# A change to a kernel

A Trainium2 kernel in Tile. Each change is traced through the code before it is run; then its result is given, and at the end why.

## The inputs

From the reference program:

~~~python
D_MODEL = 1024
BATCH = 1
SEQ = 1024
DEPTH = 1
DSA_PATTERNS = ((128, 1), (512, 4), (2048, 16))
DSA_GROUPS = 3
DSA_HEADS = 8
DSA_HEAD_DIM = 64
DSA_WIDTH = DSA_HEADS * DSA_HEAD_DIM
DSA_BLOCK = 128
ROPE_THETA = 10000.0
GDN_HEADS = 8
GDN_KEY_DIM = 64
GDN_VAL_DIM = 64
GDN_K_WIDTH = GDN_HEADS * GDN_KEY_DIM
GDN_V_WIDTH = GDN_HEADS * GDN_VAL_DIM
GDN_CONV = 4
GDN_CHUNK = 64
NORM_EPS = 1e-6
IN_SIZES = (
    DSA_GROUPS * 3 * DSA_WIDTH,
    DSA_WIDTH,
    2 * GDN_K_WIDTH + GDN_V_WIDTH,
    GDN_V_WIDTH,
    GDN_HEADS,
    GDN_HEADS,
    D_MODEL,
    D_MODEL,
)
IN_WIDTH = sum(IN_SIZES)
kernel_name = 'hybrid_dilated_attn_gated_deltanet_block'
_drawn_inputs = setup_inputs
def setup_inputs(seed: int = 0) -> dict:
    key = jax.random.key(seed)
    ks = jax.random.split(key, 12)
    f32 = jnp.float32
    x = jax.random.normal(ks[0], (BATCH, SEQ, D_MODEL), f32)
    norm_w = 1.0 + 0.05 * jax.random.normal(ks[1], (DEPTH, D_MODEL), f32)
    w_in = jax.random.normal(ks[2], (DEPTH, D_MODEL, IN_WIDTH), f32) * D_MODEL ** -0.5
    conv_w = jax.random.normal(ks[3], (DEPTH, GDN_CONV, 2 * GDN_K_WIDTH + GDN_V_WIDTH), f32) * GDN_CONV ** -0.5
    a_log = jnp.log(jax.random.uniform(ks[4], (DEPTH, GDN_HEADS), f32, 1.0, 16.0))
    dt_bias = 0.5 * jax.random.normal(ks[5], (DEPTH, GDN_HEADS), f32)
    gdn_norm_w = 1.0 + 0.05 * jax.random.normal(ks[6], (DEPTH, GDN_VAL_DIM), f32)
    w_up_a = jax.random.normal(ks[7], (DEPTH, DSA_WIDTH, D_MODEL), f32) * DSA_WIDTH ** -0.5
    w_up_b = jax.random.normal(ks[8], (DEPTH, GDN_V_WIDTH, D_MODEL), f32) * GDN_V_WIDTH ** -0.5
    w_out = jax.random.normal(ks[9], (DEPTH, D_MODEL, D_MODEL), f32) * D_MODEL ** -0.5
    final_norm_w = 1.0 + 0.05 * jax.random.normal(ks[10], (D_MODEL,), f32)
    return {'x': x, 'norm_w': norm_w, 'w_in': w_in, 'conv_w': conv_w, 'a_log': a_log,
            'dt_bias': dt_bias, 'gdn_norm_w': gdn_norm_w, 'w_up_a': w_up_a, 'w_up_b': w_up_b,
            'w_out': w_out, 'final_norm_w': final_norm_w}
def setup_inputs(seed=0):
    import zlib
    import numpy as np
    out = dict(_drawn_inputs(seed))
    spreads = {}
    factors = {'gdn_norm_w': 3.654}
    for name, (base, spread) in spreads.items():
        noise = np.random.default_rng([zlib.crc32(name.encode()), seed]).standard_normal(out[name].shape)
        drawn = base * np.exp(spread * noise) if base else spread * noise
        out[name] = jnp.asarray(drawn.astype(out[name].dtype))
    for name, factor in factors.items():
        out[name] = (out[name] * factor).astype(out[name].dtype)
    return out
~~~

## The kernel

This version passes the check below. Parts that the changes do not touch are left out, as marked.

~~~python
from contextlib import ExitStack
from itertools import zip_longest
import numpy as np
import concourse.bass as bass
import concourse.tile as tile
from concourse import mybir
from concourse._compat import with_exitstack
F32 = mybir.dt.float32
F16 = mybir.dt.float16
BF16 = mybir.dt.bfloat16
AF = mybir.ActivationFunctionType
ALU = mybir.AluOpType
AX = mybir.AxisListType
PSUM = bass.MemoryType.PSUM
S = 1024
# ... lines 16 to 31 left out
RUNS7 = 28
SEVENS = ([att_unit(g, hs, w) for g in (1, 0) for hs in range(2) for w in range(2)]
          + [U_GATE + i for i in (0, 6, 7)] + [U_Z + i for i in range(4)])
SOLVE_LATER = 1500
ATT_LEAD = 4
ATT_PACE = (2, 2, 1)
ATT_PACE_LAST = (2, 1, 1)
V_LAG = 14
K_LAG = 4
Q_LAG = 10
PACE = (4, 2, 2)
OB_LAG = 12
ZS = 1
SCAN_LEAD = 6
# ... lines 46 to 52 stand in the diff
def hybrid_block(ctx: ExitStack, tc: tile.TileContext, A):
    nc = tc.nc
    V, SC, PE, GP = nc.vector, nc.scalar, nc.tensor, nc.gpsimd
    def STT(out, in0, scalar, in1, op0, op1, eng=None):
        (eng or V).scalar_tensor_tensor(out, in0, scalar, in1, op0=op0, op1=op1)
    def TT(out, in0, in1, op, eng=None):
        (eng or V).tensor_tensor(out, in0, in1, op)
    ctx.enter_context(tc.manual_schedule(engines={nc.tensor.engine}))
    base = ctx.enter_context(tc.tile_pool(name="base", bufs=1))
    ps = ctx.enter_context(tc.tile_pool(name="ps", bufs=1, space=PSUM))
    def bank(tag, bufs):
        return ps.tile([128, 512], F32, name=f"ps_{tag}", tag=tag, bufs=bufs)
    start = [ctx.enter_context(ExitStack()) for _ in range(2)]
    wst = ctx.enter_context(tc.tile_pool(name="wst", bufs=1))
    sp = start[0].enter_context(tc.tile_pool(name="start", bufs=1))
# ... lines 68 to 71 left out
    def load_xt(t, c):
        cs = slice(512 * c, 512 * c + 512)
# ... lines 74 to 86 left out
    ident = part(128)
# ... lines 88 to 102 left out
    V.memset(epsc, EPS)
    onec = base.tile([128, 1], F32, name="onec")
    V.memset(onec, 1.0)
    h_hi = base.tile([128, KT, S], F16, name="h_hi", tag="h_hi")
    h_lo = base.tile([128, KT, S], F16, name="h_lo", tag="h_lo")
    nw16 = base.tile([128, KT], F32, name="nw16")
    V.tensor_scalar(nw16, normw, H_SCALE, None, op0=ALU.mult)
# ... lines 110 to 116 left out
    def load_w(src, c, n=256, eng=None):
        st = wst.tile([128, 4, n], F32, name="wstage", tag="wstage", bufs=2)
        (eng or nc.gpsimd).dma_start(out=st, in_=src[:, 4 * c:4 * c + 4])
# ... lines 120 to 128 left out
    def mm3_steps(out, w, mov, ks=range(KT), first=True, last=True):
# ... lines 130 to 132 left out
        for i, k in enumerate(ks):
            PE.matmul(out, lhsT=wh(k), rhs=mh(k), start=first and i == 0, stop=False, skip_group_check=True)
            PE.matmul(out, lhsT=wh(k), rhs=ml(k), start=False, stop=False, skip_group_check=True)
            last_pe[0] = PE.matmul(out, lhsT=wl(k), rhs=mh(k), start=False, stop=last and i == len(ks) - 1,
                                   skip_group_check=True).ins.name
            yield
    def mm3(*a, **kw):
        for _ in mm3_steps(*a, **kw):
            pass
    def proj(w, ct, hf, out):
        hi, lo = w
        p = bank("mm", 3)
        cs, ts = slice(ct * 128, ct * 128 + 128), slice(hf * 512, hf * 512 + 512)
        n = 0
        for _ in mm3_steps(p, (lambda k: hi[:, k, cs], lambda k: lo[:, k, cs]),
# ... lines 148 to 151 left out
            yield
    class Feed:
        def __init__(self):
            self.units, self.done, self.cur, self.late, self.now = [], set(), None, [], 0
        def add(self, name, src, gen):
            self.units.append((name, src, gen))
        def later(self, n, fn):
            self.late.append((self.now + n, fn))
        def ahead(self, i, left):
            if i < len(self.units):
                src = self.units[i][1]
                steps = [src.load] + [lambda n=n: src.split(n) for n in range(src.SPLITS)]
                busy = isinstance(self.units[i - 1][1], Seven)
                for at, fn in zip(src.AFTER_SEVEN if busy else src.AFTER, steps):
                    if (RUNS7 if busy else RUNS) - left >= at:
# ... lines 167 to 173 left out
        def step(self):
            if self.cur is None:
                if len(self.done) == len(self.units):
                    return False
                _, src, gen = self.units[len(self.done)]
                for n in range(src.SPLITS):
                    src.split(n)
                self.cur, self.left = gen(src.blocks), src.RUNS
            self.ahead(len(self.done) + 1, self.left)
            next(self.cur)
            self.left -= 1
            if self.left == 0:
                assert next(self.cur, "end") == "end"
                self.done.add(self.units[len(self.done)][0])
# ... lines 188 to 190 left out
        def tick(self, n, limit=None):
            for _ in range(n):
# ... lines 193 to 207 left out
    class Normal:
        SPLITS, RUNS, AFTER, AFTER_SEVEN = 2, RUNS, (0, 8, 14), (1, 18, 21)
        def __init__(self, src):
            self.src, self.blocks, self.st, self.split_done = src, [], None, 0
        def load(self):
            if self.st is None:
                with tc.high_priority():
                    self.st = [load_w(self.src, c) for c in range(2)]
# ... lines 216 to 224 left out
    class Seven:
        SPLITS, RUNS, AFTER, AFTER_SEVEN = 4, RUNS7, (0, 20, 27), (1, 14, 20, 26)
        PAIRS = (("11", "11+21"), ("11+21+22", "12"), ("21+22", "22"), ("11+12+21+22",))
        def __init__(self, unit):
            self.src, self.blocks, self.part, self.split_done = A["w7"][SEVENS.index(unit)], [], {}, 0
        def load(self):
            if self.part:
                return
            with tc.high_priority():
                for n in range(2):
                    st = wst.tile([128, 4, 256], F32, name="wstage", tag="wstage", bufs=2)
                    st = st.rearrange("p a b -> p (a b)").rearrange("p (s n) -> p s n", n=512)
                    nc.gpsimd.dma_start(out=st, in_=self.src[:, 2 * n:2 * n + 2])
                    for j in range(2):
                        self.part["11 21 22 12".split()[2 * n + j]] = st[:, j]
        def split(self, n):
# ... lines 241 to 245 left out
            for b, name in enumerate(self.PAIRS[n]):
                if name not in self.part:
# ... lines 248 to 250 left out
                    in_turn(V.tensor_tensor(self.part[name], self.part[x], self.part[y], ALU.add))
# ... lines 252 to 258 left out
    def by_token(g):
        def product(n, w, p, first):
            for i in range(4):
                def rows(x):
                    if g == 0:
                        return lambda k: x(k)[:, 128 * i:128 * i + 128]
                    return lambda k: x(k).rearrange("p (n r) -> p r n", r=4)[:, i]
                for _ in mm3_steps(p[:, 128 * i:128 * i + 128], [rows(x) for x in mov7[n]],
                                   [lambda k, x=x: x[:, k] for x in w], ks=range(4), first=first and i == 0):
                    pass
                yield
        return product
    def seven_products(blocks, out, product=by_channel):
        x, q = bank("mm", 3), bank("mm", 3)
        def step(n, p, fn, first=False):
            for i, _ in enumerate(product(n, blocks[n], p, first)):
                if i == 3:
                    fn()
                yield
        def copy(dst, src):
            with tc.high_priority():
                SC.copy(dst, src)
        y, rest = [], []
        def seed_y():
            y.append(bank("mm", 3))
# ... lines 284 to 287 left out
        yield from step(0, x, seed_y, True)
        yield from step(1, q, keep, True)
        yield from step(2, x, lambda: copy(q, x))
# ... lines 291 to 302 left out
    def add_squares(i, acc, c):
        eng = GP
        for k in (4 * c, 4 * c + 2):
            dst = acc if k == 0 else sp.tile([128, 2, 256], F32, name="sq", tag="sq", bufs=2)
# ... lines 307 to 341 left out
            junk = sp.tile([128, 2, 256], F32, name="sq", tag="sq", bufs=2).rearrange("p a b -> p (a b)")
            SC.activation(junk, xt[:, t, 512 * c:512 * c + 512], AF.Square, accum_out=ss[:, 2 * t + c:2 * t + c + 1])
        s0, s1 = ss[:, 2 * t:2 * t + 1], ss[:, 2 * t + 1:2 * t + 2]
        SC.activation(s0, s0, AF.Identity, bias=epsc, scale=1.0 / D)
        SC.activation(s1, s1, AF.Sqrt, bias=s0, scale=1.0 / D)
# ... lines 347 to 362 left out
    def rows_product(ps_, w, t, c):
        ts = slice(t * 128, t * 128 + 128)
        for a, b in ((0, h_hi), (0, h_lo), (1, h_hi)):
            for ct in range(2):
                for k in range(4 * c, 4 * c + 4):
                    PE.matmul(ps_[ct][:, ts], lhsT=w[a][:, k, ct * 128:ct * 128 + 128], rhs=b[:, k, ts],
                              start=(a == 0 and b is h_hi and t == 0 and k == 0), stop=(a == 1 and k == KT - 1),
                              skip_group_check=True)
    src = [A["w"][att_unit(2, 0, i)] for i in range(2)]
# ... lines 372 to 468 left out
    def rope_evict(p, ct, offset=None, rest=None):
        with tc.high_priority(offset=offset):
# ... lines 471 to 476 left out
    def rope_half(g, pt, hf, ab, offset=0):
        d = DIL[g]
        ts = slice(hf * 512, hf * 512 + 512)
        with tc.high_priority(offset=offset):
            cos, sin = tabs[:, 0, ts], tabs[:, 1, ts]
            for n, (u, v, op) in (("A", (0, 1, ALU.subtract)), ("B", (1, 0, ALU.add))):
# ... lines 483 to 488 left out
                ov = o.rearrange("p (n r) -> p r n", r=d)
                nn = 512 // d
                dst = [pt[n + x].rearrange("p (r n) -> p r n", r=d)[:, :, hf * nn:hf * nn + nn]
# ... lines 492 to 504 left out
    def rope_unit(g, tiles, what):
        def start():
            pt = rope_tiles()
# ... lines 508 to 529 left out
        for pt, banks in zip(pts, qk):
# ... lines 531 to 539 left out
        for pt, banks in zip(pts, ab):
            rope_half(g, pt, 1, [rope_evict(p, ct) for ct, p in enumerate(banks)])
        for pt, pc in zip(pts, pieces):
# ... lines 543 to 597 left out
    def att_run(g, hs, ts, pace):
# ... lines 599 to 611 left out
        def scores(s):
# ... lines 613 to 619 left out
            psc = bank("S", 2)
            ks = slice(kb[0] * 128, kb[0] * 128 + 128 * nk)
            qs = slice(j * 128, j * 128 + 128)
            for u in range(2):
                hd = 2 * u + par
                out = psc[:, u * 256:u * 256 + 128 * nk]
                PE.matmul(out, lhsT=Qh[:, hd, qs], rhs=K[:, hd, ks], start=(u == 0), stop=False,
                          skip_group_check=True)
                PE.matmul(out, lhsT=Ql[:, hd, qs], rhs=K[:, hd, ks], start=False, stop=True,
                          skip_group_check=True)
            P = ap.tile([128, 2, 256], F32, name="sm", tag="sm", bufs=2)
            Ps[s] = P
            for u in range(2):
                hd = 2 * u + par
                with tc.high_priority():
                    V.tensor_tensor_reduce(P[:, u, :128 * nk], psc[:, u * 256:u * 256 + 128 * nk], mask,
                                           -cexp, -NEG, ALU.add, ALU.min, accum_out=osb[:, 256 + hd:257 + hd])
# ... lines 637 to 640 left out
        def turn(s):
            nk = len(blocks(steps[s][0]))
            P = Ps.pop(s)
            pt = bank("G", 2)
            for u in range(2):
                for i in range(nk):
                    c = (u * nk + i) * 128
                    PE.transpose(pt[:, c:c + 128], P[:, u, i * 128:i * 128 + 128], ident)
# ... lines 649 to 651 left out
            with tc.high_priority():
                SC.copy(th[:, :n], pt[:, :n])
                TT(tl[:, :n], pt[:, :n], th[:, :n], ALU.subtract)
            ths[s] = th, tl
        def values(s):
# ... lines 657 to 660 left out
            if par == 0:
                pos[j] = bank("O", 1)
            po = pos[j]
            for u in range(2):
                hd = 2 * u + par
                out = po[:, hd * 64:hd * 64 + 64]
                vs = slice(hd * 64, hd * 64 + 64)
                for i, b in enumerate(kb):
                    c = slice((u * nk + i) * 128, (u * nk + i) * 128 + 128)
                    PE.matmul(out, lhsT=th[:, c], rhs=Vh[:, b, vs], start=(hd == 0 and i == 0), stop=False,
                              skip_group_check=True)
                    PE.matmul(out, lhsT=th[:, c], rhs=Vl[:, b, vs], start=False, stop=False,
                              skip_group_check=True)
                    PE.matmul(out, lhsT=tl[:, c], rhs=Vh[:, b, vs], start=False, stop=(i == nk - 1),
                              skip_group_check=True)
# ... lines 676 to 678 left out
            SC.copy(osb[:, :256], po[:, :256])
            if g == 1:
                dst = dram[g, hs].rearrange("(n r) c -> r n c", r=4)[j // 2, 128 * (j % 2):128 * (j % 2) + 128]
                nc.scalar.dma_start(out=dst, in_=osb)
# ... lines 683 to 687 left out
        for s in range(n + 2):
            if s < n:
                scores(s)
                yield pace[0]
            if 0 <= s - 1 < n:
                turn(s - 1)
                yield pace[1] + (s >= n)
            if 0 <= s - 2 < n:
                values(s - 2)
                yield pace[2] + 2 * (s > n)
    def combine(hs, j, osb):
        rows = slice(j * 128, j * 128 + 128)
        og = ap.tile([128, 2, 264], F32, name="og", tag="og", bufs=OG)
        for i, g in enumerate((1, 2)):
            nc.sync.dma_start(out=og[:, i], in_=dram[g, hs][rows])
        md = ap.tile([128, 3, 8], F32, name="md", tag="md", bufs=2)
        V.tensor_copy(md[:, 0], osb[:, 256:264])
        V.tensor_copy(md[:, 1:3], og[:, :, 256:264])
# ... lines 706 to 711 left out
        SC.activation(f, sml, AF.Exp, scale=-1.0)
        TT(sml, f, md[:, :, 4:8], ALU.mult)
        TT(mx[:, 1], sml[:, 0], sml[:, 1], ALU.add)
        TT(mx[:, 1], mx[:, 1], sml[:, 2], ALU.add)
        V.reciprocal(mx[:, 2], mx[:, 1])
        STT(f, f, 1.0 / H_SCALE, mx[:, 2:3].to_broadcast([128, 3, 4]), ALU.mult, ALU.mult)
        def hv(x):
            return x.rearrange("p (h v) -> p h v", v=64)
        for i, src in ((1, og[:, 0, :256]), (2, og[:, 1, :256]), (0, osb[:, :256])):
            TT(hv(src), hv(src), f[:, i, :, None].to_broadcast([128, 4, 64]), ALU.mult)
        acc = osb[:, :256]
        TT(acc, acc, og[:, 0, :256], ALU.add)
        TT(acc, acc, og[:, 1, :256], ALU.add)
        def turn_out():
            pt = bank("G", 2)
            for c in range(2):
                PE.transpose(pt[:, c * 128:c * 128 + 128], acc[:, c * 128:c * 128 + 128], ident)
            SC.copy(acc, pt[:, :256])
            nc.scalar.dma_start(out=oa_d[2 * hs:2 * hs + 2, :, rows].rearrange("c p i -> p c i"),
# ... lines 731 to 740 left out
    def gate_unit(i, out):
        br, u = ("a", i) if i < 4 else ("b", i - 4)
        def gen7(w):
# ... lines 744 to 746 left out
            yield from seven_products(w, take)
        def gen(w):
            for c in range(2):
                for hf in range(2):
# ... lines 751 to 753 left out
                    yield from proj(w, c, hf, take)
        add_unit(("gate", i), U_GATE + i, gen, gen7)
    def gate_spill(br, dt, hf, p, rest=None):
        if (br, dt) not in gsp:
            gsp[br, dt] = tc.dram_tile([128, S], F32, name=f"gsp{br}{dt}")
# ... lines 759 to 762 left out
        SC.activation(t, p, AF.Tanh, scale=0.5 * P_SCALE)
# ... lines 764 to 768 left out
    def sums_of_h(k):
        x = {}
        for i in range(2):
            for j in range(2):
                x[i, j] = rp.tile([128, 512], F32, name="hx", tag=f"rt{j + 1}" if i == 0 else "ro", bufs=1 if i == 0 else 2)
                ts = slice(512 * j, 512 * j + 512)
                in_turn(V.tensor_tensor(x[i, j], h_hi[:, 4 * i + k, ts], h_lo[:, 4 * i + k, ts], ALU.add))
# ... lines 776 to 791 left out
    for s in sets:
        if s != sets[0]:
            for what, n in enumerate("qk"):
# ... lines 795 to 800 left out
    for s, nxt in zip(sets, sets[1:]):
# ... lines 802 to 807 left out
        names = [n for n, _, _ in feed.units]
        left = sum(u.RUNS for _, u, _ in feed.units[len(feed.done):names.index(("v",) + nxt) + 1])
# ... lines 810 to 814 left out
    kp = ctx.enter_context(tc.tile_pool(name="keys", bufs=1))
    kT = [kp.tile([128, 16, 64], F32, name=f"kT{c}", tag="kT", bufs=4) for c in range(4)]
# ... lines 817 to 819 left out
    def conv_unit(hb, what, dst_of, then=None):
        def gen(w):
            for c in range(2):
                cidx = 4 * what + 2 * hb + c
                dst = dst_of(c)
                last = []
                for hf in range(2):
                    def take(p):
                        with tc.high_priority():
                            xc = pp_.tile([128, 515], F32, name="xc", tag="xc", bufs=2)
                            if hf == 0:
                                V.memset(xc[:, 0:3], 0.0)
                            else:
                                V.tensor_copy(xc[:, 0:3], last[0][:, 512:515])
# ... lines 834 to 836 left out
                            for j in (2, 1, 0):
                                STT(a, xc[:, j:j + 512], cw[:, cidx, j:j + 1], a, ALU.mult, ALU.add)
                            th = pp_.tile([128, 512], F32, name="cth", tag="cth", bufs=1)
                            SC.activation(th, a, AF.Tanh)
                            if hb == 0:
                                STT(dst[:, 8 * hf:8 * hf + 8].rearrange("p c i -> p (c i)"), th, 1.0, a,
                                    ALU.add, ALU.mult)
                            else:
                                dv = dst[:, 8 * hf:8 * hf + 8].rearrange("p (t c) i -> p t c i", c=2)
                                tv, av = [x.rearrange("p (t c i) -> p t c i", c=2, i=64) for x in (th, a)]
                                for b in range(2):
                                    STT(dv[:, :, b], tv[:, :, 1 - b], 1.0, av[:, :, 1 - b], ALU.add, ALU.mult)
                        last.append(xc)
                        if hf == 1 and then:
                            then(c, dst)
                    yield from proj(w, c, hf, take)
        feed.add(("gdn", hb, what), Normal(A["w"][gdn_unit(hb, what)]), gen)
    def by_chunk(dst, x, hbs=(0, 1)):
        for hb in hbs:
# ... lines 856 to 861 stand in the diff
    gate_unit(2, gate_spill)
    ba = pp_.tile([128, 8, 16], F32, name="ba")
    pba = bank("O", 1)
    for t in range(8):
        tk = slice(t * 128, t * 128 + 128)
        for k in range(KT):
            PE.matmul(pba[:, t * 32:t * 32 + 32], lhsT=h_hi[:, k, tk], rhs=wbas[:, k], start=(t == 0 and k == 0),
                      stop=False, skip_group_check=True)
            PE.matmul(pba[:, t * 32:t * 32 + 16], lhsT=h_lo[:, k, tk], rhs=wbas[:, k, 0:16], start=False,
                      stop=(k == KT - 1), skip_group_check=True)
        feed.tick(1)
    pv = pba[:, :256].rearrange("p (t c) -> p t c", c=32)
    SC.activation(ba, pv[:, :, 16:32], AF.Copy, scale=P_SCALE)
    STT(ba, pv[:, :, 0:16], P_SCALE, ba, ALU.mult, ALU.add)
# ... lines 876 to 879 left out
    V.tensor_scalar(beta, beta, 1.0, None, op0=ALU.add)
    V.reciprocal(beta, beta)
    TT(gg, ba[:, :, 8:16], dtb[:, None, :].to_broadcast([128, 8, 8]), ALU.add)
    STT(tmpa, gg, -1.0, gg, ALU.mult, ALU.max)
    SC.activation(tmpa, tmpa, AF.Exp, scale=-1.0)
    SC.activation(tmpa, tmpa, AF.Ln, bias=onec)
    STT(gg, gg, 0.0, tmpa, ALU.max, ALU.add)
# ... lines 887 to 889 left out
    eG = kp.tile([128, 8, 8], F32, name="eG")
    eGs = kp.tile([128, 8, 2, 4], F32, name="eGs")
# ... lines 892 to 894 left out
    pg = bank("G", 2)
    gx = pp_.tile([128, 8, 2, 8], F32, name="gx")
    for c2 in range(2):
        V.tensor_scalar(gx[:, :, c2], gg, half_ind[:, c2:c2 + 1], None, op0=ALU.mult)
    for h2 in range(2):
        PE.matmul(pg[64 * h2:64 * h2 + 64, 128:192], lhsT=ones[:, 0:64],
                  rhs=gx.rearrange("p t c (q e) -> p (t c) q e", e=2)[:, :, :, h2],
                  start=True, stop=True, skip_group_check=True)
    hi4 = bg[:, :, :, 4:8]
    for b in range(2):
        PE.matmul(pg[64 * b:64 * b + 64, 192:256], lhsT=ident[:, 64 - 64 * b:128 - 64 * b], rhs=hi4,
                  start=False, stop=True, skip_group_check=True)
    SC.copy(hi4, pg[:, 192:256].rearrange("p (a t h) -> p a t h", a=2, t=8))
    ggf = gg.rearrange("p t h -> p (t h)")
# ... lines 909 to 915 stand in the diff
    feed.run(att_run(*sets[-1], tiles[sets[-1]], ATT_PACE_LAST))
    feed.flush()
    att.close()
    gs_ = ctx.enter_context(ExitStack())
    gs = gs_.enter_context(tc.tile_pool(name="gsmall", bufs=1, side="right"))
    gctx = ctx.enter_context(ExitStack())
    gp = gctx.enter_context(tc.tile_pool(name="gdn", bufs=1, side="right"))
    p2_ = pctx.enter_context(tc.tile_pool(name="gpre2", bufs=1))
    def bc(x, n):
        return x[..., None].to_broadcast(list(x.shape) + [n])
    E, MT = [], []
    for hb in range(2):
        E.append(gp.tile([128, 8, 2, 2, 64], F32, name=f"E{hb}"))
        MT.append(gp.tile([128, 8, 2, 2, 64], F32, name=f"MT{hb}"))
    qT = [gp.tile([128, 16, 64], F32, name=f"qT{c}") for c in range(4)]
    Sb = gs.tile([128, 4, 64], F32, name="Sb")
    GP.memset(Sb, 0.0)
# ... lines 933 to 937 left out
    rq = gs.tile([128, 8, 8], F32, name="rq")
# ... lines 939 to 941 left out
    rqs = gs.tile([128, 8, 2, 4], F32, name="rqs")
    bgks = gs.tile([128, 8, 2, 4], F32, name="bgks")
    def rnorm(dst, ssum, post):
        SC.activation(ssum, ssum, AF.Sqrt, bias=epsc)
        V.reciprocal(dst, ssum)
        if post != 1.0:
            V.tensor_scalar(dst, dst, post, None, op0=ALU.mult)
    def heads_h2(x):
        return x.rearrange("p t (q e) -> p t e q", e=2)
    def decay(hb):
        gh = heads_h2(gg[:, :, 4 * hb:4 * hb + 4])
        for t in range(8):
# ... lines 954 to 957 left out
            p = bank("G", 2)
            PE.matmul(p[:, :256], lhsT=later, rhs=gm.rearrange("p a b c -> p (a b c)"), start=True, stop=False)
            PE.matmul(p[:, :256], lhsT=ident_b, rhs=hide_b[:, None, :].to_broadcast([128, 4, 64]),
# ... lines 961 to 965 left out
    def spill_keys(hb, t0, p):
        hs = slice(4 * hb, 4 * hb + 4)
# ... lines 968 to 973 left out
    def sumsq(hb, src, dst, take=None):
        for t0 in range(0, 8, 2):
            p = bank("S", 2)
            for t in (0, 1):
                for c in range(2):
                    o = (2 * t + c) * 128
                    PE.transpose(p[:, o:o + 128],
                                 src[2 * hb + c][:, 2 * (t0 + t):2 * (t0 + t) + 2].rearrange("p c i -> p (c i)"), ident)
            if take:
                take(hb, t0, p)
            with tc.high_priority():
                SC.activation(p, p, AF.Square)
                V.tensor_reduce(dst[:, t0:t0 + 2], p.rearrange("p (t h c) -> p t h c", t=2, c=64), AX.X, ALU.add)
            feed.tick(2)
    def pairs(hb, src, dst):
        for t0 in (0, 4):
            ps2 = [bank("G", 2), bank("G", 2)]
            for tt in range(4):
                for c in range(2):
                    for h2, c2 in ((0, 0), (1, 1), (0, 1), (1, 0)):
                        rows = slice(64 * h2, 64 * h2 + 64)
                        ch = 2 * (t0 + tt) + c2
                        o = (tt * 2 + c) * 64
                        PE.matmul(ps2[h2][64 * c2:64 * c2 + 64, o:o + 64], lhsT=kT[2 * hb + c][rows, ch],
                                  rhs=src[2 * hb + c][rows, ch], start=(tt == 0 and c == 0), stop=True,
                                  skip_group_check=True)
            for h2 in range(2):
                fl = lambda x: x[:, t0:t0 + 4, h2].rearrange("p t q i -> p t (q i)")
                with tc.high_priority():
                    TT(fl(dst), ps2[h2].rearrange("p (t m) -> p t m", t=4), fl(E[hb]), ALU.mult)
            feed.tick(4)
    def keys_side(hb):
        hsl = slice(4 * hb, 4 * hb + 4)
# ... lines 1007 to 1009 left out
        TT(bgk[:, :, hsl], brk[:, :, hsl], eG[:, :, hsl], ALU.mult)
        by_chunk(bgks, bgk, (hb,))
        by_chunk(rks, rk, (hb,))
        pack = p2_.tile([128, 2, 8, 4], F32, name="pack", tag="pack", bufs=2)
        packs.append(pack[:, 0].rearrange("p t h -> p (t h)"))
        for i, x in enumerate((brk, rk)):
            V.tensor_copy(pack[:, i].rearrange("p t (e q) -> p t e q", e=2), heads_h2(x[:, :, hsl]))
# ... lines 1017 to 1023 left out
        pp = bank("G", 2)
        PE.transpose(pp[0:64, 0:128], pack.rearrange("p a t h -> p (a t h)"), ident)
# ... lines 1026 to 1034 left out
    def solve(hb, m_d, bsc):
# ... lines 1036 to 1039 left out
        X = p2_.tile([128, 32, 32], F32, name="X", tag="X", bufs=1)
        GP.memset(X, 0.0)
        GP.memset(X.rearrange("p a b -> p (a b)")[:, ::33], 1.0)
        for k in range(31):
# ... lines 1044 to 1046 left out
            TT(tv, As[:, k:k + 1, k + 1:].to_broadcast([128, k + 1, n]),
               X[:, :k + 1, k:k + 1].to_broadcast([128, k + 1, n]), ALU.mult)
            TT(X[:, :k + 1, k + 1:], X[:, :k + 1, k + 1:], tv, ALU.subtract)
        T1 = p2_.tile([128, 32, 32], F32, name="T1", tag="As", bufs=1)
        STT(T1, X.rearrange("p j i -> p i j"), -1.0, bsc[:, 1, :, None].to_broadcast([128, 32, 32]),
# ... lines 1052 to 1054 left out
        nc.sync.dma_start(out=u_d.rearrange("k n j i -> (k n) (j i)"), in_=X.rearrange("p j i -> p (j i)"))
        nc.sync.dma_start(out=t_d.rearrange("k n j i -> (k n) (j i)"), in_=T1.rearrange("p j i -> p (j i)"))
        return u_d, t_d
    def merge(hb, u_d, t_d, bsp):
        U = MT[hb]
# ... lines 1060 to 1068 left out
        def left(g):
            py = bank("S", 2)
            Y = p2_.tile([128, 16, 32], F32, name="Y", tag="rv", bufs=2)
            for n in range(16):
                for c2 in range(2):
                    r = 64 * c2
                    PE.matmul(py[r + 32:r + 64, n * 32:n * 32 + 32], lhsT=flat[r:r + 32, 16 * g + n, 32:64],
                              rhs=T1p[r:r + 32, 4 * g + n // 4, n % 4], start=(n == 0), stop=True,
                              skip_group_check=True)
                    yield
            for c2 in range(2):
                r = slice(64 * c2 + 32, 64 * c2 + 64)
# ... lines 1081 to 1083 left out
        def right(g):
            pu, Y = bank("O", 1), Ys[g]
            for n in range(16):
                for c2 in range(2):
                    r = 64 * c2
                    PE.matmul(pu[r:r + 32, n * 32:n * 32 + 32], lhsT=Y[r + 32:r + 64, n],
                              rhs=flat[r + 32:r + 64, 16 * g + n, 32:64], start=(n == 0), stop=True,
                              skip_group_check=True)
                    yield
            for c2 in range(2):
                r = slice(64 * c2, 64 * c2 + 32)
# ... lines 1095 to 1097 left out
        for _ in left(0):
            pass
        feed.tick(MERGE_TICKS)
        for _ in zip_longest(left(1), right(0)):
            pass
        feed.tick(MERGE_TICKS)
        for _ in right(1):
            pass
    def values(hb):
        def then(c, vT):
            h0 = 4 * hb + 2 * c
            def turn(t0):
                p = bank("O", 1)
                for tt in range(4):
                    PE.transpose(p[:, tt * 128:tt * 128 + 128],
                                 vT[:, 2 * (t0 + tt):2 * (t0 + tt) + 2].rearrange("p c i -> p (c i)"), ident)
# ... lines 1114 to 1121 left out
    for hb in range(2):
        values(hb)
        gate_unit(3 + hb, gate_spill)
    for hb in range(2):
        conv_unit(hb, 0, lambda c, hb=hb: qT[2 * hb + c],
                  lambda c, q, hb=hb: nc.sync.dma_start(out=q_d[2 * hb + c], in_=q))
    gate_unit(5, gate_spill)
    side, solved, packs = [], [], []
    for hb in range(2):
        decay(hb)
        side.append(keys_side(hb))
        with tc.high_priority(offset=-SOLVE_LATER):
# ... lines 1134 to 1139 left out
    def z_unit(br, u, take):
        def gen(w):
# ... lines 1142 to 1144 left out
            yield from seven_products(w, out)
        feed.add(("z", br, u), Seven(U_Z + 2 * (br == "b") + u), gen)
    def z_silu(out, p, rest):
# ... lines 1148 to 1152 left out
        SC.activation(th, p, AF.Tanh, scale=0.5 * P_SCALE)
        STT(out, th, 1.0, p, ALU.add, ALU.mult)
    def z_now(br, ct, hf, p, rest):
        ts = slice(hf * 512, hf * 512 + 512)
        gate = late[0].tile([128, 512], F32, name="zs", tag="zs", bufs=ZS)
        z_silu(gate, p, rest)
        oa = late[0].tile([128, 512], F32, name="oa", tag="oa", bufs=2)
        nc.sync.dma_start(out=oa, in_=oa_d[ct, :, ts])
        STT(gate, gate, 0.5 * P_SCALE * H_SCALE, oa, ALU.mult, ALU.mult)
        if (br, ct) not in osp:
            osp[br, ct] = late[1].tile([128, 2, S], F16, name=f"os{br}{ct}")
# ... lines 1164 to 1166 left out
    def z_keep(br, ct, hf, p, rest):
        if ct not in zs:
            zs[ct] = late[1].tile([128, S], F32, name=f"zb{ct}", tag="oTb", bufs=5)
# ... lines 1170 to 1176 left out
    def up_unit(u):
        def gen(w):
            wh, wl = w
            for c in range(2):
                dt = 2 * u + c
                cs = slice(c * 128, c * 128 + 128)
                if c == 0:
                    us = slice(u * 256, u * 256 + 256)
# ... lines 1185 to 1188 left out
                for hf in range(2):
                    ts = slice(hf * 512, hf * 512 + 512)
                    for bi, br in enumerate("ab"):
                        p = bank("S", 2) if bi == 0 else bank("mm", 3)
                        for i, _ in enumerate(mm3_steps(
# ... lines 1194 to 1196 left out
                            if i == 3:
                                STT(sig[br, dt][:, ts], sig[br, dt][:, ts], 1.0, p, ALU.add, ALU.mult)
                            if i == 3 and bi:
                                m = sig["a", dt][:, ts]
                                TT(m, m, sig["b", dt][:, ts], ALU.add)
# ... lines 1202 to 1204 left out
                            yield
        feed.add(("up", u), Normal(A["w_up"][u]), gen)
    for u in range(4):
        up_unit(u)
    def spill(x, hb, src):
        for t0 in (0, 4):
            nc.sync.dma_start(out=ua_d[x][hb][:, t0:t0 + 4],
                              in_=src[hb][:, t0:t0 + 4].rearrange("p t e q i -> p t (e q i)"))
    merge(0, *solved[0], packs[0])
    spill(0, 0, MT)
    for hb in range(2):
# ... lines 1216 to 1221 left out
            fp = ctx.enter_context(tc.tile_pool(name="fin", bufs=1))
# ... lines 1223 to 1225 left out
            feed.tick(Q_LAG)
        pairs(hb, qT, E[hb])
        spill(1, hb, E)
        sumsq(hb, qT, rq[:, :, 4 * hb:4 * hb + 4])
    feed.until(("gate", 5))
    gctx.close()
    cctx = ctx.enter_context(ExitStack())
    cp = cctx.enter_context(tc.tile_pool(name="chain", bufs=1, side="right"))
    fpb = ctx.enter_context(tc.tile_pool(name="finb", bufs=1))
    late.append(fpb)
    oss = gs.tile([128, 8, 8], F32, name="oss")
    def hv(x):
        return x.rearrange("p (h v) -> p h v", v=64)
# ... lines 1239 to 1248 stand in the diff
        at = cp.tile([128, 2, 2, 2, 64], F32, name="at", tag="at", bufs=AT)
        kdec = cp.tile([128, 8, 64], F32, name="kdec", tag="kdec", bufs=2)
        qt = cp.tile([128, 4, 2, 64], F32, name="qt", tag="qt", bufs=2)
        for hb in range(2):
            nc.sync.dma_start(out=U[:, hb].rearrange("p e q i -> p (e q i)"), in_=ua_d[0][hb][:, t])
        nc.sync.dma_start(out=kdec, in_=kd_d[t])
# ... lines 1255 to 1263 stand in the diff
            z = cp.tile([128, 4, 64], F32, name="z", tag="z", bufs=1)
            if ch:
                pkq = [bank("S", 2), bank("S", 2)]
                for i in range(2):
                    for j in range(2):
# ... lines 1269 to 1277 stand in the diff
                    for hb in range(2):
                        r = rows(c2 ^ hb)
                        TT(z[r], rvt[r, 4 * hb:4 * hb + 4], z[r], ALU.subtract)
                for e in range(2):
# ... lines 1282 to 1297 stand in the diff
            pS = [bank("G", 2), bank("G", 2)]
            for q in range(2):
                for hb, e in ((0, 0), (1, 1), (0, 1), (1, 0)):
                    r, c = rows(c2 ^ hb), 2 * hb + q
                    PE.matmul(pS[hb][rows(e), q * 64:q * 64 + 64], lhsT=kdec[r, 2 * c + e], rhs=vn[r, c2, 2 * q + e],
                              start=(q == 0), stop=True, skip_group_check=True)
            with tc.high_priority():
                for hb in range(2):
# ... lines 1306 to 1321 stand in the diff
    STT(fac, fac, 1.0 / 64.0, oss, ALU.mult, ALU.mult)
    SC.activation(fac, fac, AF.Sqrt, bias=epsc)
    V.reciprocal(fac, fac)
    TT(fac, fac, rqf, ALU.mult)
    for t in range(8):
        TT(ob[:, t], ob[:, t], bc(fac[:, t], 64), ALU.mult)
    feed.tick(OB_LAG)
    for ct in range(4):
        for hf in range(2):
            ts = slice(hf * 512, hf * 512 + 512)
            ps2 = [bank("G", 2), bank("S", 2)]
# ... lines 1333 to 1345 stand in the diff
            n = osp["b", ct]
            sc = 0.5 * P_SCALE * H_SCALE
            SC.activation(n[:, 0, ts], zs[ct][:, ts], AF.Copy, scale=sc)
            STT(n[:, 1, ts], zs[ct][:, ts], sc, n[:, 0, ts], ALU.mult, ALU.subtract)
            feed.tick(2)
    feed.until(("gate", 6))
    feed.tick(1)
    cctx.close()
    gs_.close()
    sums_.close()
    fp2 = ctx.enter_context(tc.tile_pool(name="fin2", bufs=1))
    NR = 8
    turn = [0]
    def ring(name):
        turn[0] += 1
        if turn[0] % 2:
            return kp.tile([128, 16, 64], F32, name=name, tag="kT", bufs=4).rearrange("p a b -> p (a b)")
        return fp2.tile([128, S], F32, name=name, tag="sg2", bufs=4)
# ... lines 1364 to 1369 left out
    m16.extend(base.tile([128, KT, S], F16, name=f"m{n}", tag=f"h_{n}") for n in ("hi", "lo"))
# ... lines 1371 to 1374 left out
    for t in range(8):
        tk = slice(t * 128, t * 128 + 128)
# ... lines 1377 to 1382 left out
        for c, (c0, c1) in enumerate(zip(edges, edges[1:])):
            cs = slice(c0, c1)
            p = bank("mm", 3)[:, :c1 - c0]
            mm3(p, (lambda k: m16[0][:, k, tk], lambda k: m16[1][:, k, tk]),
                (lambda k: wo16[0][:, k, cs], lambda k: wo16[1][:, k, cs]))
            STT(xr[:, cs], p, P_SCALE, xr[:, cs], ALU.mult, ALU.add)
            SC.activation(junk[:, :c1 - c0], xr[:, cs], AF.Square, accum_out=ss[:, min(c, 1):min(c, 1) + 1])
            if c:
                TT(ss[:, 0:1], ss[:, 0:1], ss[:, 1:2], ALU.add)
# ... lines 1392 to 1395 left out
        V.reciprocal(r, ss[:, 2:3])
# ... lines 1397 to 1399 left out
        else:
            V.tensor_scalar(y[:, :640], y[:, :640], r, None, op0=ALU.mult)
# ... lines 1402 to 1404 left out
def _constants():
# ... lines 1406 to 1419 left out
    ang = (np.arange(S, dtype=f)[:, None] * inv[None, :]).astype(f).astype(np.float64)
# ... lines 1421 to 1440 left out
    for hb in range(2):
# ... lines 1442 to 1447 left out
def _seven(w):
    blk = {f"{i + 1}{j + 1}": w[:, 4 * j:4 * j + 4, 128 * i:128 * i + 128].reshape(128, 512)
           for i in range(2) for j in range(2)}
    order = "11 21 22 12".split()
    return np.stack([blk[n] for n in order], axis=1)
def _layout(x, norm_w, w_in, conv_w, a_log, dt_bias, gdn_norm_w, w_up_a, w_up_b, w_out, final_norm_w):
# ... lines 1454 to 1456 left out
    rows = lambda v: np.broadcast_to(np.asarray(v).reshape(1, -1), (128, np.asarray(v).size))
    cons = np.concatenate([
# ... lines 1459 to 1462 left out
        rows(np.asarray(a_log)[0]),
        rows(np.asarray(dt_bias)[0]),
# ... lines 1465 to 1470 left out
    return {
# ... lines 1472 to 1474 left out
        "nwr": c(rows(norm_w)),
# ... lines 1476 to 1482 left out
        "fnw": c(rows(final_norm_w)),
    }
def kernel(**inputs):
# ... lines 1486 to 1491 left out
    aps["out"] = nc.dram_tensor("out_0", (S, D), F32, kind="ExternalOutput").ap()
# ... lines 1493 to 1495 left out
    return r.results[0]["out_0"].reshape(1, S, D)
~~~

## The check

Each version is built for the chip and then run in the instruction-level simulator with its race detector on. The run must end, and the outputs must be finite and agree with the reference within bounds. A version can fail by a data race, a semaphore race, a deadlock, NaN or inf, wrong values, a read of memory that it has not written, or a refusal by the build. The simulator fills memory that was never written with NaN and refuses most reads of bytes that still belong to an earlier tile. Tile gives a tile its slot at its first write; tiles of one tag take their slots in the order in which the code first writes them, while other ready work may be reordered; a deadlock over slots is found when the kernel is built. The race detector takes semaphore waits and drains, with what follows from them, as order. Queue order serves between TensorE's matmuls and transposes, except in the row-tile case below; on another engine it does not order a compute instruction's write after an earlier compute instruction's read, whatever the distance. It also counts as data races, when nothing orders them, two engines on one PSUM bank and 32-partition quadrant, reads included; two matmuls from different row tiles of one tiling mode into one bank and quadrant; and two Pool instructions in which different Q7 cores both read or both write the same 16 partitions, the cores being counted from each operand's start partition. A wait on an engine's compute instruction covers its earlier compute instructions. Most reads of SBUF or PSUM bytes last written under another tensor's name are refused, padding included.

## Change 1, to the kernel above

~~~diff
--- before.py
+++ after.py
@@ -46,7 +46,7 @@
 OG = 2
 TURN_LAG = 16
 SUMS_AT = (4, 36, 68, 100)
-AT = 1
+AT = 2
 MERGE_TICKS = 5
 M_LAG = 12
 @with_exitstack
@@ -856,6 +856,16 @@
             for b in range(2):
                 r = slice(64 * b, 64 * b + 64)
                 V.tensor_copy(dst[r, :, b ^ hb], x[r, :, 4 * hb:4 * hb + 4])
+    def turned(dst, x):
+        pt = bank("G", 2)
+        for b in range(2):
+            PE.matmul(pt[64 * b:64 * b + 64, :64], lhsT=ident[:, 64 - 64 * b:128 - 64 * b],
+                      rhs=x.rearrange("p t h -> p (t h)"), start=True, stop=True, skip_group_check=True)
+        xv = pt[:, :64].rearrange("p (t h) -> p t h", h=8)
+        for hb in range(2):
+            for b in range(2):
+                r = slice(64 * b, 64 * b + 64)
+                V.tensor_copy(dst[r, :, b ^ hb ^ 1], xv[r, :, 4 * hb:4 * hb + 4])
     for hb in range(2):
         conv_unit(hb, 1, lambda c, hb=hb: kT[2 * hb + c])
     gate_unit(1, gate_spill)
@@ -909,7 +919,7 @@
     PE.matmul(pg[:, 0:64], lhsT=upto, rhs=ggf, start=False, stop=True, skip_group_check=True)
     PE.matmul(pg[:, 64:128], lhsT=later, rhs=ggf, start=False, stop=True, skip_group_check=True)
     SC.activation(eG.rearrange("p t h -> p (t h)"), pg[:, 0:64], AF.Exp)
-    by_chunk(eGs, eG)
+    turned(eGs, eG)
     SC.activation(eGl.rearrange("p t h -> p (t h)"), pg[:, 64:128], AF.Exp)
     SC.activation(dec.rearrange("p t c q -> p (t c q)"), pg[:, 128:192], AF.Exp)
     feed.tick(ATT_LEAD)
@@ -1239,10 +1249,23 @@
     def rows(b):
         return slice(64 * b, 64 * b + 64)
     order = [(hb, j) for j in range(4) for hb in range(2)]
+    def inside(at, vn, po, c2):
+        for n, (hb, j) in enumerate(order):
+            r, o = rows(c2 ^ hb), (4 * c2 + j) * 64
+            PE.matmul(po[rows(c2 ^ hb ^ 1), o:o + 64], lhsT=at[r, hb, j % 2, j // 2], rhs=vn[r, c2, j],
+                      start=(c2 == 0 and n < 2), stop=True, skip_group_check=True)
+            yield
+    def outputs(t, po):
+        obt = ob[:, t]
+        TT(obt, obt, hv(po), ALU.add)
+        sq = cp.tile([128, 8, 64], F32, name="sq", tag="sq", bufs=1)
+        SC.activation(sq, obt, AF.Square)
+        V.tensor_reduce(oss[:, t], sq, AX.X, ALU.add)
+    ob = cp.tile([128, 8, 8, 64], F32, name="ob")
     for t in range(8):
         if t == 1:
             rnorm(rq, rq, 0.125)
-            by_chunk(rqs, rq)
+            turned(rqs, rq)
         rvt = cp.tile([128, 8, 64], F32, name="rvt", tag="rvt", bufs=2)
         nc.sync.dma_start(out=rvt, in_=rv_d[t])
         U = cp.tile([128, 2, 2, 2, 64], F32, name="U", tag="U", bufs=2)
@@ -1255,9 +1278,6 @@
         nc.sync.dma_start(out=qt, in_=q_d[:, :, 2 * t:2 * t + 2].rearrange("c p s i -> p c s i"))
         for hb in range(2):
             nc.sync.dma_start(out=at[:, hb].rearrange("p e q i -> p (e q i)"), in_=ua_d[1][hb][:, t])
-        if t == 0:
-            ob = cp.tile([128, 8, 8, 64], F32, name="ob")
-        oq = cp.tile([128, 2, 4, 64], F32, name="oq", tag="oq", bufs=1)
         vn = cp.tile([128, 2, 4, 64], F32, name="vn", tag="vn", bufs=2)
         for c2 in range(2):
             ch = 2 * t + c2
@@ -1269,9 +1289,9 @@
                         for n, (e, hb) in enumerate(((0, 0), (1, 1), (0, 1), (1, 0))):
                             b, c, o = c2 ^ hb, 2 * hb + j, (2 * i + j) * 64
                             src = qt[rows(e), c, b] if i else kT[c][rows(e), 2 * t + b]
-                            PE.matmul(pkq[e][rows(b), o:o + 64], lhsT=src, rhs=Sb[rows(e), c],
+                            PE.matmul(pkq[e][rows(b ^ i), o:o + 64], lhsT=src, rhs=Sb[rows(e), c],
                                       start=(i == 0 and j == 0), stop=True, skip_group_check=True)
-                ov, bv, ev = oq[:, c2], bgks[:, t, c2], eGs[:, t, c2]
+                ov, bv, ev = ob[:, t, 4 * c2:4 * c2 + 4], bgks[:, t, c2], eGs[:, t, c2]
                 with tc.high_priority():
                     for e in range(2):
                         TT(z[:, e::2], hv(pkq[e][:, :128]), bc(bv[:, e::2], 64), ALU.mult)
@@ -1282,16 +1302,24 @@
                     TT(ov[:, e::2], hv(pkq[e][:, 128:256]), bc(ev[:, e::2], 64), ALU.mult)
                 TT(Sb, Sb, bc(dec[:, t, c2], 64), ALU.mult)
             else:
-                GP.memset(oq[:, 0], 0.0)
+                GP.memset(ob[:, 0, :4], 0.0)
                 feed.tick(SCAN_LEAD)
                 for hb in range(2):
                     SC.copy(z[rows(hb)], rvt[rows(hb), 4 * hb:4 * hb + 4])
             feed.tick(PACE[0])
             pvn = bank("O", 1)
+            if t and c2 == 0:
+                po = bank("G", 2)
+            past = inside(*held, po, c2) if t else iter(())
             for n, (hb, j) in enumerate(order):
                 r = rows(c2 ^ hb)
                 PE.matmul(pvn[r, j * 64:j * 64 + 64], lhsT=U[r, hb, j % 2, j // 2], rhs=z[r, j],
                           start=(n < 2), stop=True, skip_group_check=True)
+                if n % 2:
+                    for _ in range(2):
+                        next(past, None)
+            if t and c2:
+                outputs(t - 1, po)
             with tc.high_priority():
                 TT(vn[:, c2], hv(pvn[:, :256]), bc(rks[:, t, c2], 64), ALU.mult)
             feed.tick(PACE[1])
@@ -1306,16 +1334,12 @@
                     sv = Sb[:, 2 * hb:2 * hb + 2]
                     TT(sv, sv, hv(pS[hb][:, :128]), ALU.add)
             feed.tick(PACE[2])
-        po = bank("G", 2)
-        for c2 in range(2):
-            for n, (hb, j) in enumerate(order):
-                r, o = rows(c2 ^ hb), (4 * c2 + j) * 64
-                PE.matmul(po[r, o:o + 64], lhsT=at[r, hb, j % 2, j // 2], rhs=vn[r, c2, j],
-                          start=(c2 == 0 and n < 2), stop=True, skip_group_check=True)
-        oq, obt = oq.rearrange("p c h v -> p (c h) v"), ob[:, t]
-        TT(obt, oq, hv(po), ALU.add)
-        SC.activation(oq, obt, AF.Square)
-        V.tensor_reduce(oss[:, t], oq, AX.X, ALU.add)
+        held = at, vn
+    po = bank("G", 2)
+    for c2 in range(2):
+        for _ in inside(*held, po, c2):
+            pass
+    outputs(7, po)
     fac = gs.tile([128, 8, 8], F32, name="fac")
     rqf = rqs.rearrange("p t c h -> p t (c h)")
     TT(fac, rqf, rqf, ALU.mult)
@@ -1333,13 +1357,13 @@
             hb, h0 = ct // 2, ct % 2 * 2
             for t in range(4):
                 for b in range(2):
-                    c2 = b ^ hb
+                    c2 = b ^ hb ^ 1
                     PE.transpose(ps2[b][:, 64 * t:64 * t + 64],
                                  ob[rows(b), 4 * hf + t, 4 * c2 + h0:4 * c2 + h0 + 2].rearrange("p h v -> p (h v)"),
                                  ident[rows(b), rows(b)])
             zv = zs[ct][:, ts].rearrange("p (t c i) -> p t c i", c=2, i=64)
             for b in range(2):
-                zc = zv[:, :, b ^ hb]
+                zc = zv[:, :, b ^ hb ^ 1]
                 STT(zc, ps2[b][:, :256].rearrange("p (t i) -> p t i", i=64), gnw, zc, ALU.mult, ALU.mult)
             if ("b", ct) not in osp:
                 osp["b", ct] = fpb.tile([128, 2, S], F16, name=f"osb{ct}", tag="oTb", bufs=5)
~~~

### Trace

1. Hunks in order.
 - `AT = 1` to `AT = 2`: SBUF tag `at`.
 - `turned` added: one `G` bank, two PE matmuls with slices of `ident`, four V copies into `dst`.
 - `by_chunk(eGs, eG)` becomes `turned(eGs, eG)`, and later `rqs` likewise.
 - `inside` and `outputs` added, `ob` allocated before the loop, new tag `sq`, tag `oq` removed.
 - `pkq` output rows become `rows(b ^ i)`; `ov` now points into `ob`; the memset goes to `ob[:, 0, :4]`.
 - `po = bank("G", 2)` moves to t >= 1, c2 = 0. The previous t's `at @ vn` matmuls are interleaved with the `pvn` matmuls of both c2 trips, and `outputs(t - 1, po)` runs in c2 = 1.
 - The end-of-t block is replaced by `held = at, vn` and a tail after the loop.
 - The final transposes use `c2 = b ^ hb ^ 1` and `zv[:, :, b ^ hb ^ 1]`.

2. `turned`, values. For b=0, `lhsT=ident[:, 64:128]` puts x rows 64-127 on output rows 0-63; for b=1, `ident[:, 0:64]` puts rows 0-63 on 64-127. K is 128 in both, so there is one row tile. The two `start=True` matmuls clear bits in disjoint quadrants. Each output is 64 columns, inside one bank. The operands are SBUF for PE and PSUM for V, both legal. Does the index agree? Output row half b' = c2^hb^1 is read at index c2; the copy writes index b'^hb^1 = c2, holding x from half b'^1 = c2^hb, the tokens meant. Agrees.

3. `turned`, slots. At `eGs`, `pg` still owes reads for `eGl` and `dec`, so it holds one G slot. `pt` takes the second once its earlier user has been read. The two Exp reads of `pg` do not depend on `pt`, so two slots suffice. At t=1, `turned(rqs, rq)` comes before `po` is first written and its V copies need nothing later. Closed.

4. `pkq`. Does `rows(b ^ i)` break the accumulate bits? For bank `pkq[e]`, i=0, j=0 runs hb=0 and hb=1, so b takes both values and `start` clears bits in both halves. The i=1 writes at columns 128-255 come later in PE order, find clear bits there and overwrite. Every matmul into `pkq[e]` reads `rows(e)`, so a bank has a single row tile. Reads of columns 0-127 give k results on half b, reads of 128-255 give q results on half b^1, matching the turned `eGs`. Closed.

5. `inside` row tiles. Contraction half is r = c2^hb and output half is c2^hb^1. For c2=0: hb=0 goes from half 0 to half 1, hb=1 from half 1 to half 0. For c2=1 it is half 1 to 0 and half 0 to 1. So output half 1 is always fed by row tile 0 and output half 0 by row tile 1. No quadrant meets two row tiles. `start=(c2 == 0 and n < 2)` covers hb=0 and hb=1, thus both halves, once. Columns `(4*c2+j)*64` reach 512 exactly. Closed.

6. Does the generator run out fully? In `for n, (hb, j) in enumerate(order)`, n = 1, 3, 5, 7 each take two steps: 8 matmuls, the length of `order`. So all eight c2=0 matmuls are issued in the c2=0 trip, and eight more in the c2=1 trip before `outputs(t - 1, po)`.

7. `held`. At t, `inside` reads `at(t-1)` and `vn(t-1)` while `at(t)` and `vn(t)` are filled. Both tags have 2 buffers, and `at(t+1)` waits only for readers within t. Closed for SBUF slots.

8. The G tag inside the loop. PSUM is 8 banks: mm 3, S 2, G 2, O 1, all 8 used. Trip t=0: no `po`; `pS = [bank("G", 2), bank("G", 2)]` takes both G slots for each c2 and frees them after `TT(sv, sv, hv(pS[hb][:, :128]), ALU.add)`. Fine.
 Trip t=1, c2=0: `po = bank("G", 2)` is first written by `inside` at n=1, so it takes a G slot. Its remaining accesses are the eight c2=1 matmuls and the `TT(obt, obt, hv(po), ALU.add)` in `outputs(0, po)`, all in the c2=1 trip.
 Still in c2=0, after `feed.tick(PACE[1])`, the unconditional `pS = [bank("G", 2), bank("G", 2)]` follows.

9. Can those two `pS` banks be placed? `pS[0]` takes the other slot at (q=0, hb=0, e=0). The next matmul, (hb=1, e=1), is the first write of `pS[1]`. Slot one belongs to `po`. Slot two belongs to `pS[0]`, which is written again at (hb=0, e=1) and in q=1, and then read by V.
 Could `pS[0]` go first? No: the kernel puts PE under `tc.manual_schedule(engines={nc.tensor.engine})`, and those later writes stand behind the `pS[1]` matmul. Could `po` go first? Its c2=1 matmuls are also on PE, behind the same instruction. Even with PE reordered, the c2=1 `inside` matmuls would have to overtake. In the written order, `pS[1]` waits for a release that only instructions after it can produce.

10. Is the hold escaped by some branch? The `po` allocation is guarded only by `t and c2 == 0`, true at t=1..7. `inside` at c2=1 uses the same `po`, since no new bank is drawn there. The `pS` lines are at c2-loop level with no condition. Three live tiles on a tag with two slots is certain at t=1. The old code drew `po` after both c2 trips, when no `pS` was pending.

11. Could work from the feed relieve it? Feed steps here draw `mm` banks, and would only add demand if they used G. They cannot release `po`. No.

12. Remaining places. `ob[:, 0, :4]` is zeroed by GP and `ob[:, t, 4*c2:...]` is written by the e=0 and e=1 TTs over all four columns, so `outputs` finds every element written. `sq` is written whole before its reduction. The final `c2 = b ^ hb ^ 1` picks, on half b, the columns whose time chunk is c2, and `zv` uses the same index: consistent. `fac` uses turned `rqs` with `oss` from turned `ob`: consistent. Growth in `cp` is 2 KiB for the second `at`, with `sq` equal in size to the removed `oq`; the full total cannot be formed from the printed lines.

13. Weighing. Layout, row tiles and SBUF rotation hold together. The one fault is `po` kept open over the c2=0 `pS` pair on a two-slot tag, and it occurs on every schedule that keeps PE in written order. The wait over slots should be found when the kernel is built, as a deadlock, before any value is computed.

Verdict before the run: it deadlocks (chance of passing: 3 in 100).

### Result

The version deadlocked.

~~~text
DeadlockException: Deadlock detected!
Tile sga0_12437 (needed by I-12438, InstDMACopy from kernel.py::1393) is waiting for a slot of tag 'kT' of pool 'keys' (bufs=4); all of that tag's slots are held by kT0_6770, kT1_6771, kT2_6772, kT3_6773.
Tile at_10892 (needed by I-10899, InstDMACopy from kernel.py::1280) is waiting for a slot of tag 'at' (without tag= or offset=, a tile's tag is its name) of pool 'chain' (bufs=2); all of that tag's slots are held by at_10458, at_10675.
Tile qt_11116 (needed by I-11120, InstDMACopy from kernel.py::1278) is waiting for a slot of tag 'qt' (without tag= or offset=, a tile's tag is its name) of pool 'chain' (bufs=2); all of that tag's slots are held by qt_10677, qt_10894.
Tile rvt_11111 (needed by I-11112, InstDMACopy from kernel.py::1270) is waiting for a slot of tag 'rvt' (without tag= or offset=, a tile's tag is its name) of pool 'chain' (bufs=2); all of that tag's slots are held by rvt_10672, rvt_10889.
Tile U_11113 (needed by I-11117, InstDMACopy from kernel.py::1276) is waiting for a slot of tag 'U' (without tag= or offset=, a tile's tag is its name) of pool 'chain' (bufs=2); all of that tag's slots are held by U_10674, U_10891.
Tile kdec_11115 (needed by I-11119, InstDMACopy from kernel.py::1277) is waiting for a slot of tag 'kdec' (without tag= or offset=, a tile's tag is its name) of pool 'chain' (bufs=2); all of that tag's slots are held by kdec_10676, kdec_10893.
Tile ps_G_10774 (needed by I-10776, InstMatmult from kernel.py::1330) is waiting for a slot of tag 'G' of pool 'ps' (bufs=2); all of that tag's slots are held by ps_G_10734, ps_G_10773.
Tile oa_11088 (needed by I-11089, InstDMACopy from kernel.py::1170) is waiting for a slot of tag 'oa' (without tag= or offset=, a tile's tag is its name) of pool 'fin' (bufs=2); all of that tag's slots are held by oa_10976, oa_11037.
[cut]
~~~

## Trying a fix

Steps 8 and 9 found it: waiting `ps_G_10774` is `pS[1]`, and the holders `ps_G_10734` and `ps_G_10773` are `po` and `pS[0]`. The repair must leave one `G` slot to `po`; `O` is free once `vn[:, c2]` is written, which `pS` needs anyway.

~~~diff
--- before.py
+++ after.py
@@ -1324,5 +1324,5 @@
                 TT(vn[:, c2], hv(pvn[:, :256]), bc(rks[:, t, c2], 64), ALU.mult)
             feed.tick(PACE[1])
-            pS = [bank("G", 2), bank("G", 2)]
+            pS = [bank("G", 2), bank("O", 1)]
             for q in range(2):
                 for hb, e in ((0, 0), (1, 1), (0, 1), (1, 0)):
~~~

`po` and `pS[0]` fill `G`. `pS[1]` takes the `O` bank after the read of `pvn`, and its own read into `Sb` comes before the next `pkq`, `z` and `pvn`, so no cycle forms. Each `pS` bank still gets one row tile per quadrant, and the PSUM total stays 8 banks. What remains is a left-out user of `O` in the feed, or an SBUF total that the second `at` buffer exceeds; neither looks likely. Chance of passing: 85 in 100.

The patched version passed the check.

The pass confirms that the two-slot `G` tag was the fault, and that `pS[1]` fits in the `O` bank; the patched version was not run on a chip. The patch cures the fault for the check. By the printed lines it gives up no overlap: the next `pvn` already waits, through `z`, `pkq` and `Sb`, for the read of `pS[1]`. By the same lines `S` would serve too; `turned` was not tested alone.

## Why change 1 failed

The rule that decides the case is that a slot is freed only by its tile's last access. The check does not state it: it gives only the first write as the start of the hold. It fits the message, where both slots are still held. What protected these lines before the change was that `po` was opened and finished after both c2 trips, so at most two `G` banks were live in the scan.

On a chip. The build stops while the instructions are being ordered, so no program exists and nothing reaches a chip.

The trace in hindsight. The forecast was right. Step 9 decided it: `pS[1]` needs a slot "that only instructions after it can produce". Step 8 had set out the two slots and the life of `po`, and step 10 fixed it at t=1, which fits the two held `at` tiles. Recounted: the odd n give 4 times 2, or 8 matmuls per trip, and one `at` tile is 512 floats, 2 KiB. Step 3's slot reading for `turned` is borne out by the patched version, which keeps it. The same pass settles, for the check, the doubts over row tiles, accumulate bits and space in steps 2, 4, 5 and 12. Step 3 rests partly on a left-out earlier user of `G`, and step 11 on feed units only partly printed.

To carry over. When a change keeps a tile open across loop trips to overlap work, count that tag's live tiles at every first write in between, and see whether the release, or anything that the release needs, must come after that write, as behind it on a queue of fixed order.
